# A change to a kernel

A Trainium2 kernel in raw Bass. Each change is traced through the code before it is run; then its result is given, and at the end why.

## The inputs

From the reference program:

~~~python
D_MODEL = 1024
BATCH = 1
SEQ = 512
DEPTH = 1
HGRN_EXPAND = 128
HGRN_WIDTH = D_MODEL
HGRN_HEADS = HGRN_WIDTH // HGRN_EXPAND
HGRN_HEAD_V = HGRN_WIDTH // HGRN_HEADS
HGRN_CHUNK = 16
POOL_WINDOWS = (2, 4, 8, 16)
POOL_GROUPS = len(POOL_WINDOWS)
POOL_WIDTH = D_MODEL
POOL_GROUP_DIM = POOL_WIDTH // POOL_GROUPS
D_FF = 4 * D_MODEL
IN_COLS = 4 * HGRN_WIDTH + POOL_WIDTH + 2 * D_MODEL
DEEPNORM_ALPHA = (2.0 * DEPTH) ** 0.25
DEEPNORM_BETA = (8.0 * DEPTH) ** -0.25
LN_EPS = 1e-5
RMS_EPS = 1e-6
DEPTH_2 = 2
HEAD_DIM = 64
FOX_HEADS = 8
RET_HEADS = 8
FOX_WIDTH = FOX_HEADS * HEAD_DIM
RET_WIDTH = RET_HEADS * HEAD_DIM
EVEN_MIX_WIDTH = FOX_WIDTH + RET_WIDTH
FOX_Q_BLOCK = 128
RET_CHUNK = 128
EVEN_SIZES = (FOX_WIDTH, FOX_WIDTH, FOX_WIDTH, FOX_HEADS, RET_WIDTH, RET_WIDTH, RET_WIDTH, EVEN_MIX_WIDTH)
EVEN_IN = sum(EVEN_SIZES)
EVEN_SPLITS = tuple(int(v) for v in np.cumsum(EVEN_SIZES)[:-1])
NSA_HEADS = 16
NSA_KV_GROUPS = 4
N_BRANCH = 3
CMP_BLOCK = 32
def setup_inputs(seed=0):
    out = dict(first_inputs(seed))
    for name, value in second_inputs(seed + 1).items():
        if name != "x":
            out[name + "_2"] = value
    return out
def setup_inputs(seed=0):
    import zlib
    import numpy as np
    out = dict(_drawn_inputs(seed))
    spreads = {}
    factors = {'lb_logits': 5.079,
     'hgrn_norm_g': 6.294,
     'pool_scale': 3.667,
     'even_b_f_2': 41.875,
     'even_gn_g_2': 2.906,
     'odd_norm_g_2': 3.447,
     'odd_b_gate_2': 7.003,
     'odd_pe_k_2': 8.0,
     'odd_pe_v_2': 3.591}
    for name, (base, spread) in spreads.items():
        noise = np.random.default_rng([zlib.crc32(name.encode()), seed]).standard_normal(out[name].shape)
        drawn = base * np.exp(spread * noise) if base else spread * noise
        out[name] = __import__('jax').numpy.asarray(drawn.astype(out[name].dtype))
    for name, factor in factors.items():
        out[name] = (out[name] * factor).astype(out[name].dtype)
    return out
~~~

## The kernel

This version passes the check below. Parts that the changes do not touch are left out, as marked.

~~~python
from contextlib import ExitStack
import numpy as np
import concourse.bass as bass
from concourse import mybir
F32 = mybir.dt.float32
U32 = mybir.dt.uint32
F16 = mybir.dt.float16
BF16 = mybir.dt.bfloat16
ALU = mybir.AluOpType
ACT = mybir.ActivationFunctionType
AX_X = mybir.AxisListType.X
RMAX = bass.bass_isa.ReduceOp.max
P = 128
SEQ = 512
# ... lines 15 to 26 left out
HD = 64
# ... lines 28 to 86 left out
    both = np.stack([up, dn])
# ... lines 88 to 96 left out
def build(nc, a, out):
# ... lines 98 to 100 left out
    with ctx:
# ... lines 102 to 108 left out
        slab = [sb(f"slab{i}", [P, 8, SEQ]) for i in range(6)]
# ... lines 110 to 112 left out
        ident = sb("ident", [P, P])
# ... lines 114 to 137 left out
        bank = ctx.enter_context(nc.psum_tensor("bank", [P, 8, SEQ], F32))
        ps = [bank[:, i, :] for i in range(8)]
        SA, SB = ps[0:4], ps[4:8]
# ... lines 141 to 145 left out
        def add(key, w, c0, n, tiles=2):
# ... lines 147 to 254 left out
        S = {}
# ... lines 256 to 275 left out
        def s_(name):
            if name in counted:
                return counted[name][0]
            if name not in S:
                S[name] = sem(name)
            return S[name]
        def n_(name, n):
            return n + (counted[name][1] if name in counted else 0)
# ... lines 284 to 348 left out
        ZBANKS = [SA[0], SA[1], SB[0], SB[1]]
# ... lines 350 to 365 left out
        def width(parts):
            t, c = parts[-1]
            return c + (t + 1) * P
# ... lines 369 to 390 left out
        FOX, NSA = Att("fox", 8, 1), Att("nsa", NH, 2)
        for x, each in (("sc", 1), ("dm", 1), ("ex", 1), ("pn", 2), ("tp0", 1), ("tp1", 1), ("te0", 1), ("te1", 1), ("pv", 1), ("y", 0)):
            both = sem("att_" + x)
            counted["fox_" + x] = both, 0
            counted["nsa_" + x] = both, each * len(FOX.steps) or FOX.heads // 2
        SCORE_SLOTS, PROB_SLOTS, TURNED_SLOTS = 2, 4, 4
        TURN_LAG, VALUE_LAG = 3, 4
        TPB = ps[4:6]
# ... lines 399 to 401 left out
        def probs(i, e, w):
            slot = 2 * (i % PROB_SLOTS) + e
            return scr[:, slot, 0:w] if slot < 6 else side[:, (10, 17)[e], 0:w]
# ... lines 405 to 414 left out
        def ret_buffer(m):
            rows = slab[0][:, 3:8, :] if m % 2 else xT[:, 0:5, :]
# ... lines 417 to 424 left out
        own_place = {
            slot_at("qf", 0): (by_rows(slab[1][:, 2:6, :]), f16_rows(slab[1][:, 6:8, :])),
            slot_at("qf", 1): (by_rows(slab[3][:, 0:4, :]), f16_rows(slab[3][:, 4:6, :])),
# ... lines 428 to 449 left out
        def behind(key, slot, distance):
# ... lines 451 to 453 left out
        def _(sp):
            sp.dma_start(wring[:, 0, :, :], stream[0][1]).then_inc(w_in[0], 16)
            for t in range(TT):
                sp.dma_start(res[:, t, :], a["x"][0, t * P:(t + 1) * P, :]).then_inc(x_in[t], 16)
                if t == 0:
                    sp.dma_start(ident[:, :], cd["ident"]).then_inc(ident_in, 16)
            for i, (_, src, n, _) in enumerate(stream):
# ... lines 461 to 469 left out
                for own, key in enumerate(("up2", "dn1")):
                    if stream[i][0] == key:
                        if i == slot_at("up2", 0):
                            sp.wait_ge(s_("o1_mm"), n_("o1_mm", 16))
                        target, quarter = list(own_place)[own], slice(2 * (i - slot_at(key, 0)), 2 * (i - slot_at(key, 0)) + 2)
# ... lines 475 to 478 left out
                if i == NSLOT - 1:
                    for dst, source in const_loads:
                        sp.dma_start(dst, source, allow_slow_non_contiguous=True).then_inc(consts_in, 16)
# ... lines 482 to 484 left out
            for half in range(2):
                sp.wait_ge(s_("rms_f_y"), TT + half)
                c = slice(half * SEQ, (half + 1) * SEQ)
# ... lines 488 to 490 left out
        def _(pool):
            def load_gain(name):
                dst, src = gain[name]
                pool.dma_start(dst, src.to_broadcast([P, DM]).rearrange("p (a n) -> p a n", a=2)).then_inc(s_(name + "_gain"), 16)
            for n in range(NSPLIT):
# ... lines 496 to 525 left out
                if n == split_index("vf", 0):
                    pool.wait_ge(s_("qf_mm"), n_("qf_mm", 4))
                    pool.dma_start(slab[3][:, :, :], cd["decay"].rearrange("p (l n) -> p l n", l=8)).then_inc(s_("decay_in"), 16)
                if n == split_index("ze", 1):
                    pool.wait_ge(s_("frow"), 1)
                    for part in range(3):
                        for e in range(2):
                            if part + e > 0:
                                first = HD * e + 8 * part
                                pool.dma_start(frow_high[first:first + 8, :], frow_parts[part]).then_inc(s_("frow_both"), 16)
                if n == split_index("oe", 2):
                    pool.wait_ge(s_("fox_pv"), len(FOX.steps))
                    load_gain("rms_o")
                    pool.dma_start(side[:, 8, :].bitcast(U32), cd["pick"]).then_inc(s_("nsa_in"), 16)
                    pool.dma_start(side[:, 9, 256:SEQ].bitcast(U32), cd["slope_row"]).then_inc(s_("nsa_in"), 16)
                    pool.dma_start(cdist, cd["cdist"]).then_inc(s_("nsa_in"), 16)
                    pool.dma_start(cmask, cd["cmask"]).then_inc(s_("nsa_in"), 16)
                    for i, x in enumerate("kv"):
                        pool.dma_start(w2[i], a[f"odd_w{x}2_2"][0].rearrange("(k p) n -> p k n", p=P)).then_inc(s_("nsa_in"), 16)
                        for o in range(2):
                            pool.dma_start(petab[i][HD * o:HD * o + HD, :],
# ... lines 547 to 554 left out
        def _(pe):
# ... lines 556 to 564 left out
            def feat_tile(name, w, wcol, src, bank, width=P, second_half=None):
                (wh, wl), (xh, xl) = w, src
                for k in range(KC):
                    if second_half and k == KC // 2:
                        pe.wait_ge(*second_half)
                    pe.matmul(bank, wh[:, k, wcol:wcol + width], xh[:, k, :], start=k == 0, stop=False)
                    pe.matmul(bank, wh[:, k, wcol:wcol + width], xl[:, k, :], start=False, stop=False)
                    mm = pe.matmul(bank, wl[:, k, wcol:wcol + width], xh[:, k, :], start=False, stop=k == KC - 1)
                mm.then_inc(s_(name + "_mm"), 1)
            def feat(name, nm, src, banks, first=0, late=None, nlate=1, before=None, between=None):
                if late:
                    (xh, xl), w = src, [slot(name)]
                    for chunks in (range(KC - nlate), range(KC - nlate, KC)):
                        for n in range(4):
# ... lines 579 to 584 left out
                            (wh, wl), ww, bank = w[n // 2], slice(n % 2 * P, n % 2 * P + P), banks[n][:, :]
# ... lines 586 to 592 left out
                for n in range(first, nm):
                    if n >= 4:
                        pe.wait_ge(s_(name + "_ev"), n_(name + "_ev", n - 3))
# ... lines 596 to 600 left out
            def tok_tile(name, w, t, src, bank):
                tt = slice(t * P, (t + 1) * P)
                for k in range(KC):
                    if name in SPLIT:
                        (wh, wl), (xh, xl) = w, src
                        width = bank.shape[-1]
                        pe.matmul(bank, xh[:, k, tt], wh[:, k, 0:width], start=k == 0, stop=False)
                        pe.matmul(bank, xh[:, k, tt], wl[:, k, 0:width], start=False, stop=False)
                        mm = pe.matmul(bank, xl[:, k, tt], wh[:, k, 0:width], start=False, stop=k == KC - 1)
# ... lines 610 to 612 left out
            def tok(name, nslots, src, banks, width=SLOTW, late=None, nlate=1, between=None):
                if late:
                    w = slot(name)
                    for chunks in (range(KC - nlate), range(KC - nlate, KC)):
                        for t in range(TT):
# ... lines 618 to 621 left out
                            (wh, wl), (xh, xl), tt = w, src, slice(t * P, (t + 1) * P)
                            for k in chunks:
                                pe.matmul(banks[t][:, 0:width], xh[:, k, tt], wh[:, k, 0:width], start=k == 0, stop=False)
                                pe.matmul(banks[t][:, 0:width], xh[:, k, tt], wl[:, k, 0:width], start=False, stop=False)
                                mm = pe.matmul(banks[t][:, 0:width], xl[:, k, tt], wh[:, k, 0:width], start=False, stop=k == KC - 1)
                            if chunks[0] > 0:
                                mm.then_inc(s_(name + "_mm"), 1)
                for s in range(1 if late else 0, nslots):
                    w = slot(name)
                    for t in range(TT):
                        n = s * TT + t
                        if n >= 4:
                            pe.wait_ge(s_(name + "_ev"), n_(name + "_ev", n - 3))
                        if between and not late and n == 2:
                            between()
                        tok_tile(name, w, t, src, banks[n % 4][:, 0:width])
            def turn_tile(name, src, banks, t):
                for h in range(2):
                    n = 2 * t + h
                    if n >= len(banks):
                        pe.wait_ge(s_(name + "_ev"), n_(name + "_ev", n - 3))
                    for j in range(4):
                        mm = pe.transpose(banks[n % len(banks)][:, j * P:(j + 1) * P],
                                          src[:, t, (4 * h + j) * P:(4 * h + j + 1) * P], ident[:, :])
                    mm.then_inc(s_(name + "_mm"), 1)
            def tok_and_norm(name, src, banks, norm, nsrc, nbanks, lag, key, fbanks, late, nlate=1, between=None):
                tok(name, 2, src, banks, late=late, nlate=nlate, between=between)
                w = [slot(name)]
                for t in range(TT):
                    for s in range(2):
                        n = 8 + 2 * t + s
                        pe.wait_ge(s_(name + "_ev"), n_(name + "_ev", n - 3))
# ... lines 654 to 661 left out
                parts = (slice(0, 2 * P), slice(2 * P, 3 * P), slice(3 * P, SEQ))
                tiles = [slice(t * P, (t + 1) * P) for t in range(TT)]
# ... lines 664 to 667 left out
                def projected(s, w, part):
                    pe.wait_ge(s_(norm + "_ev"), n_(norm + "_ev", part.stop // HD))
                    wh, wl = w
                    for m in range(2):
                        for k in range(KC):
                            bank, ww = fbanks[2 * s + m][:, part], slice(m * P, (m + 1) * P)
# ... lines 674 to 676 left out
                        if part.stop == SEQ:
                            mm.then_inc(s_(key + "_mm"), 1)
                if key in OWN:
                    w0, w1 = slot(key), slot(key)
                    pe.wait_ge(s_(name + "_ev"), n_(name + "_ev", 14))
                    projected(0, w0, tiles[0])
                    pe.wait_ge(s_(name + "_ev"), n_(name + "_ev", 16))
# ... lines 684 to 693 left out
                pe.wait_ge(s_(name + "_ev"), n_(name + "_ev", 14))
# ... lines 695 to 737 left out
                if h >= 1:
                    pe.wait_ge(s_("hg_ln"), h)
                pe.matmul(SB[1][:, :], ones[:, :], scr[:, 3 + h % 2, :], start=True, stop=True).then_inc(s_("hg_ss"), 1)
            def attention(A):
                n, steps, N = A.name, A.steps, len(A.steps)
                for i in range(N + VALUE_LAG):
                    if i < N:
                        m, b, parts = steps[i]
                        if i >= SCORE_SLOTS:
                            pe.wait_ge(s_(n + "_ex"), n_(n + "_ex", i - SCORE_SLOTS + 1))
                        for t, c in parts:
                            w = (t + 1) * P
# ... lines 750 to 753 left out
                            w = (t + 1) * P
                            for e in range(2):
                                mm = pe.matmul(scores(i, e)[:, c:c + w], A.q(2 * m + e, t), A.k(2 * m + e, b, w), start=False, stop=t == parts[-1][0])
                        mm.then_inc(s_(n + "_sc"), 1)
                    if TURN_LAG <= i < N + TURN_LAG:
                        s = i - TURN_LAG
                        for e in range(2):
                            pe.wait_ge(s_(n + "_pn"), n_(n + "_pn", 2 * s + e + 1))
                            if s >= 1:
                                pe.wait_ge(s_(n + f"_te{e}"), n_(n + f"_te{e}", s))
                            for j in range(width(steps[s][2]) // P):
                                mm = pe.transpose(TPB[e][:, j * P:(j + 1) * P], probs(s, e, SEQ)[:, j * P:(j + 1) * P], ident[:, :])
                            mm.then_inc(s_(n + f"_tp{e}"), 1)
                    if i >= VALUE_LAG:
                        s = i - VALUE_LAG
                        m, b, parts = steps[s]
                        ob = [OB[m % 2][e * HD:e * HD + HD, :] for e in range(2)]
                        first = b == 0 and parts == TILES[0]
                        if first:
                            if m >= 2:
                                pe.wait_ge(s_(n + "_y"), n_(n + "_y", m - 1))
                            if n == "nsa":
                                for e in range(2):
                                    pe.matmul(ob[e], vcmp[m // 4][:, m // 2 * HD:(m // 2 + 1) * HD], pcmp(2 * m + e), start=True, stop=True, skip_group_check=True)
                        for e in range(2):
                            pe.wait_ge(s_(n + f"_te{e}"), n_(n + f"_te{e}", s + 1))
                        for t, c in parts:
                            for j in range(t + 1):
                                for e in range(2):
                                    mm = pe.matmul(ob[e][:, t * P:(t + 1) * P], A.v(2 * m + e, b, j), turned_probs(s, e)[:, c + j * P:c + (j + 1) * P],
                                                   start=n == "fox" and first and j == 0, stop=True,
                                                   skip_group_check=True)
                        mm.then_inc(s_(n + "_pv"), 1)
            def retention():
                def pair_scores(m):
                    for group, js in enumerate(RET_GROUPS):
                        if m >= 1:
                            pe.wait_ge(s_("rt_ea"), 3 * (m - 1) + group + 1)
                        for j in js:
                            for e in range(2):
                                r = slice(e * HD, e * HD + HD)
                                mm = pe.matmul(ret_scores(e, j), slab[1][r, 4 + m, j * P:(j + 1) * P], slab[1][r, m, j * P:],
                                               start=True, stop=True)
                        mm.then_inc(s_("rt_sc"), 1)
                def values(m):
# ... lines 799 to 804 left out
                    for j in range(TT):
                        for e in range(2):
                            h = 2 * m + e
                            mm = pe.matmul(ps[6][e * HD:e * HD + HD, j * P:], vtok[:, j, 512 + h * HD:512 + (h + 1) * HD],
# ... lines 809 to 832 left out
            def turn_hidden(x):
                pe.wait_ge(s_("hid_tok"), x + 1)
                for m in range(2):
                    mm = pe.transpose(hidden_turned(x)[:, m * NG * NC:(m + 1) * NG * NC], htok[x][:, m * P:(m + 1) * P],
                                      ident[0:NG * NC, 0:NG * NC])
                mm.then_inc(s_("cmp_t"), 1)
            def second_layer(x):
# ... lines 840 to 842 left out
                if x == 0:
                    for o in range(2):
                        for m in range(2):
                            mm = pe.matmul(SA[2][o * HD:o * HD + HD, 0:NG * NC], w2[0][:, m, :], hid[0][:, m, :],
                                           start=m == 0, stop=m == 1)
                else:
                    for g in range(NG):
                        for m in range(2):
                            mm = pe.matmul(SA[3][0:NC, g * HD:(g + 1) * HD], hid[1][:, m, g * NC:(g + 1) * NC], w2[1][:, m, :],
                                           start=m == 0, stop=m == 1)
                mm.then_inc(s_("cmp_mm"), 1)
            def compressed_scores(g):
# ... lines 855 to 857 left out
                else:
                    pe.wait_ge(s_("cs_ev"), 4 * g)
                for hg in range(4):
                    h = 4 * g + hg
                    r = h % 2 * HD
                    for t in range(TT):
                        c = (hg // 2 * TT + t) * NC
                        mm = pe.matmul(SA[2 + hg % 2][:, c:c + NC], NSA.q(h, t), kcmp[r:r + HD, g * NC:(g + 1) * NC],
                                       start=True, stop=True)
                mm.then_inc(s_("cs_mm"), 1)
            def compressed_turn(piece):
                g = piece // 2
                pe.wait_ge(s_("cs_p"), g + 1)
                for n in (2 * piece, 2 * piece + 1):
                    if piece >= 1:
                        pe.wait_ge(s_("ct_ev"), n - 1)
                    for t in range(TT):
                        c = (n % 4 * TT + t) * NC
                        mm = pe.transpose(SB[2 + n % 2][0:NC, t * P:(t + 1) * P], csc[g % 2][:, c:c + NC], ident[:, :])
                    mm.then_inc(s_("ct_mm"), 1)
            def between_gates(m):
# ... lines 879 to 882 left out
                compressed_turn(m - 1)
# ... lines 884 to 939 left out
            for i, (kind, b) in enumerate(MLP):
                banks = (SA, SB)[i % 2]
                if i >= 2:
                    before, bb = MLP[i - 2]
                    pe.wait_ge(s_(f"{before}{bb}_ev"), n_(f"{before}{bb}_ev", 8 if before == "up" else 16))
# ... lines 945 to 956 left out
            feat_tile("fl", w, 0, xhalves, SA[0][0:8, :], width=8)
            pe.wait_ge(s_("vf_ev"), n_("vf_ev", 8))
            feat("qr", 4, xhalves, SB)
            pe.wait_ge(s_("fl_ev"), n_("fl_ev", 1))
            feat("kr", 4, xhalves, SA)
            pe.wait_ge(s_("qr_ev"), n_("qr_ev", 4))
            tok("vr", 2, xhalves, SB)
            pe.wait_ge(s_("kr_ev"), n_("kr_ev", 4))
            feat("ze", 8, xhalves, SA)
            pe.wait_ge(s_("ze_ev"), n_("ze_ev", 8))
            pe.wait_ge(s_("vr_ev"), n_("vr_ev", 8))
            pe.wait_ge(s_("frow_both"), 16 * 5)
            pe.wait_ge(s_("decay_in"), 32)
            attention(FOX)
            pe.wait_ge(s_("fox_y"), 4)
            retention()
            pe.wait_ge(s_("rt_ea"), 12)
# ... lines 974 to 994 left out
            def behind_first_queries():
                second_layer(1)
                tok("gl", 1, xhalves, [SA[0][:, P * t:P * t + P] for t in range(TT)], width=48)
            pe.wait_ge(s_("vw_ev"), n_("vw_ev", 4))
            feat("qo", 8, xhalves, SB, before={1: lambda: turn_hidden(1), 2: behind_first_queries,
                                               5: lambda: compressed_scores(0), 7: lambda: compressed_scores(1)})
            pe.wait_ge(s_("gl_ev"), n_("gl_ev", 1))
            feat("zo", 8, xhalves, ZBANKS, before={m: lambda m=m: between_gates(m) for m in range(1, 8)})
            compressed_turn(7)
            pe.wait_ge(s_("cs_ev"), 16)
            pe.wait_ge(s_("zo_ev"), n_("zo_ev", 8))
            pe.wait_ge(s_("ct_ev"), 16)
            pe.wait_ge(s_("ks_ev"), n_("ks_ev", 2))
            pe.wait_ge(s_("ks_half"), 2)
            pe.wait_ge(s_("kw_ev"), n_("kw_ev", 2))
            pe.wait_ge(s_("kw_half"), 2)
            attention(NSA)
            pe.wait_ge(*out_made("oo", 7))
            tok_and_norm("oo", ohalves["oo"], SA, None, None, None, 0, None, None, out_made("oo", 8))
            assert sum(taken.values()) == len(stream)
        @block.scalar
        def _(act):
            own = counter()
            def ev(name, n, dst, func=ACT.Copy, bank=None, **kw):
                act.wait_ge(s_(name + "_mm"), n_(name + "_mm", n + 1))
                act.activation(dst, bank, func, **kw).then_inc(s_(name + "_ev"), 1)
                act.wait_ge(s_(name + "_ev"), own(s_(name + "_ev")))
# ... lines 1022 to 1073 left out
            def period(key, slot=0):
                high(behind(key, slot, 1))
# ... lines 1076 to 1085 left out
            def following(key, slot=0):
                size_of(behind(key, slot, 2))
# ... lines 1088 to 1249 left out
            def hidden_high(b, q):
# ... lines 1251 to 1254 left out
                rows = slice(2 * q, 2 * q + 2)
# ... lines 1256 to 1292 left out
            for m in range(4):
                ev("qf", m, slab[0][:, m, :], bank=SB[m][:, :], scale=undo_q("qf", m // 2))
                if m == 1:
                    size_of(slot_at("kf", 1))
            for m in range(4):
                if m % 2 == 0:
                    period("kf", m // 2)
                ev("kf", m, slab[0][:, 4 + m, :], bank=SA[m][:, :], scale=undo("kf", m // 2))
# ... lines 1301 to 1335 left out
            for m in range(8):
                if m % 2 == 0:
                    period("ze", m // 2)
                act.wait_ge(s_("ze_mm"), n_("ze_mm", m + 1))
                if m >= 2:
                    act.wait_ge(s_("ze_ev"), n_("ze_ev", m - 1))
                act.activation(scr[:, m % 2, :], SA[m % 4][:, :], ACT.Sigmoid, scale=undo("ze", m // 2)).then_inc(s_("ze_sg"), 1)
                act.wait_ge(s_("ze_sg"), own(s_("ze_sg")))
                if m % 2 == 0:
                    following("ze", m // 2)
            def attention(A):
                n, steps, N = A.name, A.steps, len(A.steps)
                per, pairs = len(TILES) * A.branches, A.heads // 2
                name = {"fox": "oe", "nsa": "oo"}[n]
                highs = {VALUE_LAG + per * (m + 1) + 1: m for m in range(pairs)}
                for i in range(max(highs) + 1):
                    if i in highs:
                        out_high(name, highs[i], A.y(highs[i]), n + "_y", highs[i] + 1)
                    if TURN_LAG <= i < N + TURN_LAG:
                        s = i - TURN_LAG
                        w = width(steps[s][2])
                        if s >= TURNED_SLOTS:
                            act.wait_ge(s_(n + "_pv"), n_(n + "_pv", s - TURNED_SLOTS + 1))
                        for e in range(2):
                            act.wait_ge(s_(n + f"_tp{e}"), n_(n + f"_tp{e}", s + 1))
                            act.activation(turned_probs(s, e)[:, 0:w], TPB[e][:, 0:w], ACT.Copy).then_inc(s_(n + f"_te{e}"), 1)
                    if i < N:
                        parts = steps[i][2]
                        act.wait_ge(s_(n + "_dm"), n_(n + "_dm", i + 1))
                        for e in range(2):
                            if i >= PROB_SLOTS:
                                act.wait_ge(s_(n + f"_tp{e}"), n_(n + f"_tp{e}", i - PROB_SLOTS + 1))
# ... lines 1368 to 1373 left out
            act.wait_ge(s_("ze_ev"), n_("ze_ev", 8))
# ... lines 1375 to 1416 left out
            def block_rows(x, name, m):
# ... lines 1418 to 1420 left out
                act.activation(a2[x][HD:P, 2 * m, 0:SEQ - 1], rows[:, 1:SEQ], ACT.Copy, scale=undo(name, 0)[0:HD, :]).then_inc(s_(name + "_ev"), 1)
                act.wait_ge(s_(name + "_ev"), own(s_(name + "_ev")))
            def keys_twice(x, name, m):
# ... lines 1424 to 1426 left out
                act.activation(kdup[x][HD:P, 2 * m, :], rows, ACT.Copy, scale=undo(name, 0)[0:HD, :]).then_inc(s_(name + "_ev"), 1)
                act.wait_ge(s_(name + "_ev"), own(s_(name + "_ev")))
# ... lines 1429 to 1441 left out
            def compressed_copy(piece):
                for n in (2 * piece, 2 * piece + 1):
                    act.wait_ge(s_("ct_mm"), n + 1)
                    act.activation(pcmp(n), SB[2 + n % 2][0:NC, :], ACT.Copy).then_inc(s_("ct_ev"), 1)
                    act.wait_ge(s_("ct_ev"), own(s_("ct_ev")))
# ... lines 1447 to 1480 left out
            for m in range(8):
# ... lines 1482 to 1488 left out
                if m == 2:
                    act.wait_ge(s_("gl_ev"), n_("gl_ev", 1))
                    act.activation(gates[:, :, :], gates[:, :, :], ACT.Sigmoid).then_inc(s_("gate"), 1)
                    act.wait_ge(s_("gate"), own(s_("gate")))
# ... lines 1493 to 1502 left out
            for m in range(8):
# ... lines 1504 to 1506 left out
                if m >= 2:
                    act.wait_ge(s_("zo_ev"), n_("zo_ev", m - 1))
                act.activation(scr[:, m % 2, :], ZBANKS[m % 4][:, :], ACT.Sigmoid, scale=undo("zo", m // 2)).then_inc(s_("zo_sg"), 1)
# ... lines 1510 to 1521 left out
        def _(dve):
# ... lines 1523 to 1562 left out
            def gated_scale(name):
                c, first = out_column(name), split_index(name, 0)
                dve.wait_ge(s_("out_all"), OUTS.index(name) + 1)
                if name == "oe":
                    dve.scalar_tensor_tensor(xexp[:, c], obound[:, 2:3], float(HD) ** 0.5, obound[:, 1:2], ALU.mult, ALU.max).then_inc(dve_chain, 1)
# ... lines 1568 to 1616 left out
            def after(key, slot=0):
                measure(behind(key, slot, 2))
            def turned_low(name, banks, t):
                i = INPUTS.index(name)
                for h in range(2):
                    n = 2 * t + h
                    dve.wait_ge(s_("x_high"), 8 * (i - (i > 0)) + n + 1)
                    dve.scalar_tensor_tensor(xhalves[1][:, 4 * h:4 * h + 4, t * P:(t + 1) * P],
                                             banks[n % len(banks)][:, :].rearrange("p (j n) -> p j n", j=4), xsc[:, i:i + 1],
                                             xhalves[0][:, 4 * h:4 * h + 4, t * P:(t + 1) * P], ALU.mult,
                                             ALU.subtract).then_inc(s_(name + "_ev"), 1)
            def folded(x):
                return x.rearrange("p (a n) -> p a n", a=2)
            def first_stats(name, t):
                dve.wait_ge(s_(name + "_ev"), n_(name + "_ev", TT + t + 1))
# ... lines 1632 to 1647 left out
            def rms_norm(name, dst, t):
# ... lines 1649 to 1651 left out
                if name == "rms_f" and t == TT - 1:
                    for half in range(2):
                        dve.scalar_tensor_tensor(folded(dst[:, t, :])[:, half, :], folded(res[:, t, :])[:, half, :], stat[:, t, 17:18],
                                                 gain[name][0][:, half, :], ALU.mult, ALU.mult).then_inc(s_(name + "_y"), 1)
# ... lines 1656 to 1658 left out
            def add(name, n, s, t, banks, alpha):
# ... lines 1660 to 1665 left out
                ins.then_inc(s_(name + "_ev"), 1)
# ... lines 1667 to 1689 left out
            def hidden_scale(b):
                dve.wait_ge(s_("hid_rows"), 8 * (b + 1))
                dve.tensor_reduce(xmax[:, b:b + 1], hmax[:, b % 2, :], AX_X, ALU.max).then_inc(s_("hid_max"), 1)
                c = slice(HIDDEN + b, HIDDEN + b + 1)
# ... lines 1694 to 1696 left out
            def hidden_low(b, q):
                dve.wait_ge(s_("hid_high"), 4 * b + q + 1)
                x, (high_half, low_half) = hidden(b)
                rows = slice(2 * q, 2 * q + 2)
                dve.scalar_tensor_tensor(low_half[:, rows, :], x[:, rows, :], xsc[:, HIDDEN + b:HIDDEN + b + 1],
                                         high_half[:, rows, :], ALU.mult, ALU.subtract).then_inc(s_("hid_low"), 1)
            def add_and_norm(name, banks, alpha, ln, rms, dst, nbanks, key):
                for s in range(2):
# ... lines 1705 to 1707 left out
                    for t in range(TT):
                        add(name, 4 * s + t, s, t, banks, alpha)
                        if t == 1:
                            after(name, s)
# ... lines 1712 to 1717 left out
                for t in range(TT):
                    for s in (2, 3):
                        add(name, 8 + 2 * t + s - 2, s, t, banks, alpha)
                    dve.wait_ge(s_(name + "_ev"), n_(name + "_ev", 10 + 2 * t))
                    if ln:
                        if rms and t >= 2:
                            turned_low(rms, nbanks, t - 2)
                        if rms and t >= 1:
                            rms_norm(rms, dst, t - 1)
# ... lines 1727 to 1736 left out
                    else:
# ... lines 1738 to 1742 left out
                        rms_norm(rms, dst, t)
                        if nbanks and t >= 1:
                            turned_low(rms, nbanks, t - 1)
                if rms and ln:
                    rms_norm(rms, dst, TT - 1)
# ... lines 1748 to 1787 left out
            for m in range(8):
# ... lines 1789 to 1794 left out
                for j in range(g + 1):
                    d = 1 << j
                    dst = wpad[j % 2]
                    dve.tensor_tensor(dst[:, CH:], cur[:, CH:], cur[:, CH - d:PADW - d], ALU.add).then_inc(dve_chain, 1)
                    dve.wait_ge(dve_chain, own(dve_chain))
                    cur = dst
# ... lines 1801 to 1805 left out
                if m % 2 == 0:
                    after("pool", g)
            for i in range(4):
                before("gb", i)
                after("gb", i)
            for i in range(4):
                before("f", i)
                after("f", i)
# ... lines 1814 to 1820 left out
            after("wp")
            for m in range(8):
# ... lines 1823 to 1830 left out
                if m % 2 == 1:
                    after("q", m // 2)
# ... lines 1833 to 1845 left out
            for i in range(4):
                before("v", i)
                after("v", i)
# ... lines 1849 to 1949 left out
            for m in range(8):
# ... lines 1951 to 1958 left out
                if m % 2 == 1:
                    after("wa", m // 2)
# ... lines 1961 to 1972 left out
            for i, (kind, b) in enumerate(MLP):
                split_behind = {1: 0, 2: 1, 4: 2, 6: 3}.get(i)
                if kind == "up":
                    if split_behind is not None:
                        hidden_scale(split_behind)
                    for m in range(8):
                        if m % 2 == 0:
                            before(f"up{b}", m // 2)
                        dve.wait_ge(s_(f"up{b}_ev"), n_(f"up{b}_ev", m + 1))
# ... lines 1982 to 1988 left out
                        if m % 2 == 1:
                            after(f"up{b}", m // 2)
# ... lines 1991 to 1997 left out
            def decayed(name, banks, o):
                for m in range(4):
# ... lines 2000 to 2002 left out
                    dve.scalar_tensor_tensor(slab[1][:, o + m, :], banks[m][:, :], undo(name, m // 2), slab[3][:, o + m, :],
                                             ALU.mult, ALU.mult).then_inc(s_(name + "_ev"), 1)
                    if m % 2 == 1:
                        after(name, m // 2)
            measure(slot_at("kf", 1))
            for key, slots in (("kf", 2), ("vf", 2)):
                for i in range(slots):
                    before(key, i)
                    after(key, i)
# ... lines 2012 to 2028 left out
                dve.wait_ge(dve_chain, own(dve_chain))
            dve.tensor_copy(frow_parts[2], frow[2]).then_inc(s_("frow"), 1)
            dve.wait_ge(s_("frow"), own(s_("frow")))
            after("vr", 0)
            before("vr", 1)
            after("vr", 1)
            def silu(name, dst, banks, behind=None):
                for m in range(8):
                    if m % 2 == 0:
                        before(name, m // 2)
                    dve.wait_ge(s_(name + "_sg"), n_(name + "_sg", m + 1))
                    dve.scalar_tensor_tensor(dst[:, m, :], banks[m % 4][:, :], undo(name, m // 2), scr[:, m % 2, :], ALU.mult,
                                             ALU.mult).then_inc(s_(name + "_ev"), 1)
                    if behind and m in behind:
                        behind[m]()
                    if m % 2 == 1:
                        after(name, m // 2)
            dve.tensor_reduce(xmax[:, 1:2], vtok[:, :, 0:512], mybir.AxisListType.XY, ALU.max, apply_absolute_value=True)
            dve.tensor_reduce(xmax[:, 2:3], gng[:, :], AX_X, ALU.max, apply_absolute_value=True)
            def bound_behind(name, row):
                dve.wait_ge(s_(name + "_ev"), n_(name + "_ev", row + 1))
                gate_bound(name, slab[5], row)
            def centre(s):
                dve.wait_ge(s_("vr_ev"), n_("vr_ev", TT * (s + 1)))
                v = vtok[:, :, 512 + s * SLOTW:512 + (s + 1) * SLOTW].rearrange("p t (h d) -> p t h d", d=HD)
                sums = tmin[:, :].rearrange("p (t h) -> p t h", t=TT)
                dve.tensor_reduce(sums, v, AX_X, ALU.add).then_inc(dve_chain, 1)
                dve.wait_ge(dve_chain, own(dve_chain))
                dve.scalar_tensor_tensor(v, sums.unsqueeze(3).to_broadcast([P, TT, 4, HD]), -1.0 / HD, v, ALU.mult,
                                         ALU.add).then_inc(s_("vr_centred"), 1)
                dve.wait_ge(s_("vr_centred"), own(s_("vr_centred")))
            with_each = {m: lambda m=m: bound_behind("ze", m - 1) for m in range(1, 8)}
            with_each[0] = lambda: centre(0)
            with_each[2] = lambda: (bound_behind("ze", 1), centre(1))
            silu("ze", slab[5], SA, with_each)
            bound_behind("ze", 7)
            def attention(A):
                n, steps, N = A.name, A.steps, len(A.steps)
                per, pairs = len(TILES) * A.branches, A.heads // 2
                name = {"fox": "oe", "nsa": "oo"}[n]
                lows = {VALUE_LAG + per * (m + 1) + 2: m for m in range(pairs)}
                for i in range(max(lows) + 1):
                    if i == 6:
# ... lines 2072 to 2074 left out
                    if i < N:
                        dve.wait_ge(s_(n + "_sc"), n_(n + "_sc", i + 1))
                        for t, c in steps[i][2]:
# ... lines 2078 to 2081 left out
                        for part, (t, c) in enumerate(steps[i][2]):
# ... lines 2083 to 2085 left out
                    if 1 <= i < N + 1:
                        s = i - 1
                        dve.wait_ge(s_(n + "_ex"), n_(n + "_ex", s + 1))
                        m, b, parts = steps[s]
                        c = 4 * (s % 4)
                        cols_of = slice(c, c + 2 * len(parts))
                        dve.reciprocal(trec[:, cols_of], tsum[:, cols_of]).then_inc(dve_chain, 1)
                        dve.wait_ge(dve_chain, own(dve_chain))
                        for e in range(2):
                            h = 2 * m + e
                            for part, (t, c) in enumerate(parts):
                                pr = probs(s, e, SEQ)[:, c:c + (t + 1) * P]
                                if n == "fox":
                                    ins = dve.tensor_scalar(pr, pr, pair_stat(trec, s, part, e), None, ALU.mult)
                                else:
                                    ins = dve.tensor_scalar(pr, pr, pair_stat(trec, s, part, e), gates[:, t, 3 * h + 1 + b:3 * h + 2 + b],
                                                            ALU.mult, ALU.mult)
                            ins.then_inc(s_(n + "_pn"), 1)
                    if VALUE_LAG + 1 <= i <= N + VALUE_LAG and (i - VALUE_LAG - 1) % per == per - 1:
                        pair_out(A, (i - VALUE_LAG - 1) // per)
            def pair_out(A, m):
                n = A.name
                dve.wait_ge(s_(n + "_pv"), n_(n + "_pv", len(TILES) * A.branches * (m + 1)))
                ob = OB[m % 2]
                dve.tensor_tensor(A.y(m), ob[:, :], slab[5][:, m, :], ALU.mult).then_inc(s_(n + "_y"), 1)
                dve.wait_ge(s_(n + "_y"), own(s_(n + "_y")))
            def retention_out(m):
# ... lines 2113 to 2115 left out
                dve.scalar_tensor_tensor(scr[:, 4, :], scr[:, m % 2, :], gng[:, m:m + 1], slab[5][:, 4 + m, :], ALU.mult, ALU.mult).then_inc(dve_chain, 1)
# ... lines 2117 to 2119 left out
                dve.tensor_tensor(slab[5][:, 4 + m, :], scr[:, 4, :], root, ALU.mult).then_inc(s_("yr"), 1)
# ... lines 2121 to 2132 left out
            out_low("oe", 4, slab[5][:, 4, :])
            out_low("oe", 5, slab[5][:, 5, :])
            retention_out(2)
            retention_out(3)
            out_low("oe", 6, slab[5][:, 6, :])
            out_low("oe", 7, slab[5][:, 7, :])
            norm_bound("rms_o")
            add_and_norm("oe", SA, 1.0, None, "rms_o", normed, SB, "kc")
            def add_positions(x, name):
                for m in range(2):
                    g = slice(2 * m, 2 * m + 2)
                    dve.wait_ge(s_(name + "_ev"), n_(name + "_ev", m + 1))
                    dve.wait_ge(s_(name + "_half"), m + 1)
                    rows = a2[x][:, g, :]
                    taken = bass.AP(tensor=rows.tensor, offset=rows.offset, ap=[list(rows.ap[0]), [2, 16], [SEQ, 2], [16, NC]])
# ... lines 2148 to 2154 left out
            def second_half(x, name, dst, m, shift):
                dve.wait_ge(s_(name + "_mm"), n_(name + "_mm", m + 1))
                rows = (SA, SB)[x][m][HD:P, :]
                dve.tensor_scalar(dst[0:HD, 2 * m + 1, :], rows, undo(name, 0)[HD:P, :], None, ALU.mult)
                dve.tensor_scalar(dst[HD:P, 2 * m + 1, 0:SEQ - shift], rows[:, shift:SEQ], undo(name, 0)[HD:P, :], None, ALU.mult)                    .then_inc(s_(name + "_half"), 1)
            after("kc")
# ... lines 2161 to 2168 left out
            after("ks")
# ... lines 2170 to 2172 left out
            after("kw")
# ... lines 2174 to 2177 left out
            after("vs")
            before("cv0")
            after("vw")
            before("cv1")
            after("cv1")
            hidden_silu(1)
            before("qo", 0)
            after("qo", 0)
# ... lines 2186 to 2190 left out
            after("gl")
            def compressed_start(g):
                if g == 0:
                    dve.wait_ge(s_("gate"), 1)
# ... lines 2195 to 2199 left out
                for hg in range(4):
                    c = slice(hg * TT * NC, (hg + 1) * TT * NC)
                    dve.scalar_tensor_tensor(csc[b][:, c], cdist, SLOPE[4 * g + hg],
                                             SA[2 + hg % 2][:, hg // 2 * TT * NC:(hg // 2 + 1) * TT * NC], ALU.mult, ALU.add)\
                        .then_inc(s_("cs_ev"), 1)
                    dve.wait_ge(s_("cs_ev"), own(s_("cs_ev")))
                dve.wait_ge(s_("cs_ev"), 4 * g + 4)
# ... lines 2207 to 2228 left out
            for i in range(1, 4):
                before("qo", i)
                after("qo", i)
# ... lines 2232 to 2236 left out
            dve.wait_ge(dve_chain, own(dve_chain))
            dve.tensor_reduce(xmax[0:NC, 2:3], vcmp[0], AX_X, ALU.max, apply_absolute_value=True)
            blocks_behind = {0: lambda: compressed_end(1), 2: lambda: compressed_start(2), 3: lambda: compressed_end(2),
                             4: lambda: compressed_start(3), 5: lambda: compressed_end(3)}
            def behind_gate(m):
                if m in blocks_behind:
                    blocks_behind[m]()
                if m >= 1:
                    bound_behind("zo", m - 1)
            silu("zo", slab[5], ZBANKS, {m: lambda m=m: behind_gate(m) for m in range(8)})
            bound_behind("zo", 7)
            attention(NSA)
            add_and_norm("oo", SA, 1.0, None, "rms_f", res, None, None)
_INS = {
    "x": None, "w_in": None, "lb_logits": None, "hgrn_norm_g": None, "w_a": None, "w_pool": None, "pool_scale": None,
    "w_out": None, "ln1_g": None, "ln1_b": None, "w_up": None, "w_down": None, "ln2_g": None, "ln2_b": None,
    "even_norm_g_2": None, "even_w_in_2": None, "even_b_f_2": None, "even_gn_g_2": None, "even_w_out_2": None,
    "odd_norm_g_2": None, "odd_w_in_2": None, "odd_b_gate_2": None, "odd_pe_k_2": None, "odd_pe_v_2": None,
    "odd_wk1_2": None, "odd_wk2_2": None, "odd_wv1_2": None, "odd_wv2_2": None, "odd_w_out_2": None, "final_g_2": None,
}
def kernel(**inputs):
# ... lines 2258 to 2267 left out
    out = nc.dram_tensor("result", (1, SEQ, DM), F32, kind="ExternalOutput").ap()
# ... lines 2269 to 2271 left out
~~~

## The check

Each version is built for the chip and then run in the instruction-level simulator with its race detector on. The run must end, and the outputs must be finite and agree with the reference within bounds. A version can fail by a data race, a semaphore race, a deadlock, NaN or inf, wrong values, a read of memory that it has not written, or a refusal by the build. The simulator fills memory that was never written with NaN and refuses most reads of bytes that still belong to an earlier tile.

## Change 1, to the kernel above

~~~diff
--- before.py
+++ after.py
@@ -757,13 +757,17 @@
                         mm.then_inc(s_(n + "_sc"), 1)
                     if TURN_LAG <= i < N + TURN_LAG:
                         s = i - TURN_LAG
+                        pe.wait_ge(s_(n + "_pn"), n_(n + "_pn", 2 * s + 2))
+                        if s >= 1:
+                            for e in range(2):
+                                pe.wait_ge(s_(n + f"_te{e}"), n_(n + f"_te{e}", s))
+                        for j in range(width(steps[s][2]) // P):
+                            mm = [None, None]
+                            for e, half in ((0, 0), (1, 1), (0, 1), (1, 0)):
+                                r = slice(half * HD, half * HD + HD)
+                                mm[e] = pe.transpose(TPB[e][:, j * P + half * HD:j * P + half * HD + HD], probs(s, e, SEQ)[r, j * P:(j + 1) * P], ident[r, r])
                         for e in range(2):
-                            pe.wait_ge(s_(n + "_pn"), n_(n + "_pn", 2 * s + e + 1))
-                            if s >= 1:
-                                pe.wait_ge(s_(n + f"_te{e}"), n_(n + f"_te{e}", s))
-                            for j in range(width(steps[s][2]) // P):
-                                mm = pe.transpose(TPB[e][:, j * P:(j + 1) * P], probs(s, e, SEQ)[:, j * P:(j + 1) * P], ident[:, :])
-                            mm.then_inc(s_(n + f"_tp{e}"), 1)
+                            mm[e].then_inc(s_(n + f"_tp{e}"), 1)
                     if i >= VALUE_LAG:
                         s = i - VALUE_LAG
                         m, b, parts = steps[s]
~~~

### Trace

1. The diff has one hunk, in PE `attention(A)`, the block that turns probabilities.
   - The `pn` waits for `e` = 0 and 1 become one wait for `2 * s + 2`.
   - Both `te{e}` waits move in front of all transposes.
   - Each 128x128 transpose becomes two transposes of a 64-partition input, `r` = 0:64 or 64:128, with `ident[r, r]`. They write 64-column halves of `TPB[e]`, which is `ps[4]` or `ps[5]`.
   - The order is (e,half) = (0,0), (1,1), (0,1), (1,0). The `tp0` and `tp1` increments sit on `mm[0]` and `mm[1]` after the `j` loop.

2. Shapes and values. For `j` = 0, `e` = 0, `half` = 0 the input is `probs(s, 0, SEQ)[0:64, 0:128]`, so K = 64 and M = 128. The identity is 64x64, so N = 64, and the output is 128 partitions by columns 0:64. For `half` = 1 the input is partitions 64:128 and the output is columns 64:128. At `j` = 3 the columns are 384:448 and 448:512, inside one 512-column bank. The concatenation equals the old full transpose. Input and identity start at the same partition (0 or 64). `turn_hidden` already uses an identity cut to the input's partition count. Shapes and values give no fault.

3. Are all the bytes read written beforehand? Step `s` has `w = width(steps[s][2])`, and the `j` loop still covers `w // P` blocks. Both halves together read the same 128 partitions as before. DVE issues `ins.then_inc(s_(n + "_pn"), 1)` once per `e`, so 2 at `s` = 0, 4 at `s` = 1 and `2N` at the last. The new wait needs exactly 2, 4 and `2N`. For NSA, `n_` adds `2 * len(FOX.steps)`, matching the `pn` entry of `counted`. The single wait covers both heads.

4. Could the stronger wait in front cause a deadlock? PE trip `i` = 3 has `s` = 0 and needs `pn` = 2. DVE trip 1 makes both increments in one `for e` loop with no wait between them, after `ex` reaches 1. ACT makes that `ex` on trip 0 without any `tp` wait, since `i >= PROB_SLOTS` fails. On trip 4, `s` = 1 needs `te0` = `te1` = 1. ACT trip 3 makes these after `tp0` = `tp1` = 1 from PE trip 3. On a middle trip, `i` = 10, PE needs `te` = 7 from ACT trip 9. ACT there waits for `pv` >= 6 - 4 + 1 = 3, and PE trip 9 has already issued value step 5, so `pv` = 6. The last turn, `i` = N + 2 with `s` = N - 1, needs `te` = N - 1 from ACT trip N + 1. No cycle appears. The `dm` side on DVE is partly left out, but no printed DVE line waits on `tp`.

5. Are the increments placed on the right instructions? After the last `j`, `mm[0]` is the (0,1) transpose and `mm[1]` the (1,0) transpose. Each is the last write of its bank. The earlier (0,0) transpose ran on the other row tile, but the Trainium skill, "TensorE: Matmul & The Clock Gate", states that matmuls complete in program order, so an increment on a later one covers it. Each semaphore rises by one per step, so the ACT waits `s + 1` and `i - PROB_SLOTS + 1` keep their meaning. No semaphore race follows.

6. Can a transpose overwrite `TPB[e]` while ACT still reads it? For `s` >= 1 both `te0` and `te1` must reach `s` before any of the transposes of the step. ACT's `then_inc(s_(n + f"_te{e}"), 1)` sits on the copy that reads the bank, so the read is finished. Closed by those waits. The engine boundary PE against ACT is safe.

7. PE against PE is a different matter. K = 64 at partitions 0:64 occupies the lower rows of the array and K = 64 at 64:128 the upper rows. These are distinct row tiles. Per `j` the sequence is:
   - T1: lower rows into `ps[4]`, columns 0:64.
   - T2: upper rows into `ps[5]`, columns 64:128.
   - T3: upper rows into `ps[4]`, columns 64:128.
   - T4: lower rows into `ps[5]`, columns 0:64.

   T1 and T3 write one bank, all four quadrants, from different row tiles. T2 and T4 do the same in `ps[5]`. The Trainium skill, page "PSUM — Partial Sum Buffer", says that different row tiles cannot access one bank at the same time, that software must synchronize them, and that such writes were measured to raise the collision even though both come from TensorE. Disjoint columns do not help, because the bank is the unit.

8. Does anything order T1 before T3? There is no semaphore wait between them. Neither shares rows with the other. T2 shares rows with T3 but not with T1. The alternation keeps same-bank neighbours one instruction apart. With equal lengths and ordered starts, T3 streams only after T2, which started after T1, so actual overlap may be short or absent. That is a timing argument and not a dependency, and the concurrency of row tiles is what the split relies on. The same pattern recurs between `j` trips: T3 (upper, `ps[4]`) precedes the next T1 (lower, `ps[4]`).

9. Do the other row-tiled matmuls keep to the rule? `ret_scores(e, j)` takes rows `e * HD` with a bank choice by `e`. `compressed_scores` takes rows `h % 2 * HD` into `SA[2 + hg % 2]`, so each row tile has its own bank. `scores(i, e)` is selected by `e` as well; its definition is left out. The old transposes used all 128 rows, so queue order was enough. The new code is the first printed place where two disjoint row tiles share a bank without a wait.

10. Weighing: arithmetic, counts, slot reuse and waits hold. The one fault candidate is the pair T1/T3 (and T2/T4), present from the first FOX turning step with `j` = 0. It would be reported as a PSUM bank conflict, before any wrong value is seen. The remaining doubt is whether the alternated order counts as sufficient separation for the detector. The forecast is a data race on `ps[4]`.

Verdict before the run: it fails with a data race (chance of passing: 37 in 100).

### Result

The version failed with a data race.

~~~text
PsumBankConflict: PSUM bank conflict (core 0): PE WRITE(bank) and the earlier PE WRITE(bank) both use PSUM bank 4, partitions 0-31, and nothing orders them: the earlier instruction is PE instruction #6117 and engine PE is only synchronized with PE instructions through #6104. PSUM collision: two Tensor Engine matmuls from different row tiles (stationary operands at SBUF partitions 0 and 64, tiling mode 64x128) write the same PSUM bank quadrant (partitions 0-127 and 0-127) without ordering. The PE array runs different row tiles of one tiling mode concurrently; on trn2 this is NRT error 1004 (PSUM_COLLISION) at 4 or more fp32 columns per matmul and silently wrong sums at 1-2 columns.
Prior Instruction I-7135 :  PE Matmult wait:S[att_pn]>=2 out=[dt.float32@bank_set+2048:[[4096, 128], [1, 64]]] in=[dt.float32@ident_set:[[128, 64], [1, 64]], dt.float32@scr_set:[[3072, 64], [1, 128]]] start_tensor_calc=True stop_tensor_calc=True is_transpose=True tile_size=(64, 128) tile_position=(0, 0) 
Current Instruction I-7137 :  PE Matmult out=[dt.float32@bank_set+2112:[[4096, 128], [1, 64]]] in=[dt.float32@ident_set+8256:[[128, 64], [1, 64]], dt.float32@scr_set+196608:[[3072, 64], [1, 128]]] start_tensor_calc=True stop_tensor_calc=True is_transpose=True tile_size=(64, 128) tile_position=(64, 0) 
~~~

## Trying a fix

Step 7 found it: PE I-7135 (tile_position (0, 0), offset 2048) and PE I-7137 (tile_position (64, 0), offset 2112) are its T1 and T3 in PSUM bank 4, unordered. A repair must put a completion wait between row tiles per bank; doubled `tp` counts provide one without another semaphore.

~~~diff
--- before.py
+++ after.py
@@ -390,5 +390,5 @@
                 return slab[5][:, m, :]
         FOX, NSA = Att("fox", 8, 1), Att("nsa", NH, 2)
-        for x, each in (("sc", 1), ("dm", 1), ("ex", 1), ("pn", 2), ("tp0", 1), ("tp1", 1), ("te0", 1), ("te1", 1), ("pv", 1), ("y", 0)):
+        for x, each in (("sc", 1), ("dm", 1), ("ex", 1), ("pn", 2), ("tp0", 2), ("tp1", 2), ("te0", 1), ("te1", 1), ("pv", 1), ("y", 0)):
             both = sem("att_" + x)
             counted["fox_" + x] = both, 0
@@ -762,11 +762,16 @@
                             for e in range(2):
                                 pe.wait_ge(s_(n + f"_te{e}"), n_(n + f"_te{e}", s))
-                        for j in range(width(steps[s][2]) // P):
+                        for turn in range(2):
                             mm = [None, None]
-                            for e, half in ((0, 0), (1, 1), (0, 1), (1, 0)):
-                                r = slice(half * HD, half * HD + HD)
-                                mm[e] = pe.transpose(TPB[e][:, j * P + half * HD:j * P + half * HD + HD], probs(s, e, SEQ)[r, j * P:(j + 1) * P], ident[r, r])
-                        for e in range(2):
-                            mm[e].then_inc(s_(n + f"_tp{e}"), 1)
+                            for j in range(width(steps[s][2]) // P):
+                                for e in range(2):
+                                    half = (e + turn) % 2
+                                    r = slice(half * HD, half * HD + HD)
+                                    mm[e] = pe.transpose(TPB[e][:, j * P + half * HD:j * P + half * HD + HD], probs(s, e, SEQ)[r, j * P:(j + 1) * P], ident[r, r])
+                            for e in range(2):
+                                mm[e].then_inc(s_(n + f"_tp{e}"), 1)
+                            if turn == 0:
+                                for e in range(2):
+                                    pe.wait_ge(s_(n + f"_tp{e}"), n_(n + f"_tp{e}", 2 * s + 1))
                     if i >= VALUE_LAG:
                         s = i - VALUE_LAG
@@ -1362,5 +1367,5 @@
                             act.wait_ge(s_(n + "_pv"), n_(n + "_pv", s - TURNED_SLOTS + 1))
                         for e in range(2):
-                            act.wait_ge(s_(n + f"_tp{e}"), n_(n + f"_tp{e}", s + 1))
+                            act.wait_ge(s_(n + f"_tp{e}"), n_(n + f"_tp{e}", 2 * s + 2))
                             act.activation(turned_probs(s, e)[:, 0:w], TPB[e][:, 0:w], ACT.Copy).then_inc(s_(n + f"_te{e}"), 1)
                     if i < N:
@@ -1369,5 +1374,5 @@
                         for e in range(2):
                             if i >= PROB_SLOTS:
-                                act.wait_ge(s_(n + f"_tp{e}"), n_(n + f"_tp{e}", i - PROB_SLOTS + 1))
+                                act.wait_ge(s_(n + f"_tp{e}"), n_(n + f"_tp{e}", 2 * (i - PROB_SLOTS + 1)))
                             for part, (t, c) in enumerate(parts):
                                 cc = slice(c, c + (t + 1) * P)
~~~

In each pass one row tile owns each bank; the wait for `2 * s + 1` orders the swap, and the `te` waits order the next step behind ACT's copies. ACT waits for `2 * s + 2`, and probability reuse for twice the old count. NSA starts at `2 * len(FOX.steps)`. The wait on PE's own increments cannot form a cycle. The main risk is a left-out line that waits on the old `tp` count, which seems unlikely. Chance of passing: 88 in 100.

The patched version passed the check.

The run confirms that a completion wait between the row tiles cures the fault; the patched version was not run on a chip. Such a wait is not the only repair, as "must" suggested: a separate bank for each row tile, or full-height transposes as before, would also keep the rule. All T1 and T2 blocks of a step now precede the swap, so the patch gives up overlap between the two passes, while two row tiles in separate banks stay free to overlap within each. The wait, the regrouped passes and the doubled counts were run only together, and that no left-out line waits on the old `tp` count was a guess.

## Why change 1 failed

The rule is in the message and in the Trainium skill, "PSUM — Partial Sum Buffer": different row tiles of one tiling mode run concurrently and must not write one bank × quadrant at the same time, and software must synchronise them. Before the change each transpose used all 128 rows, so there was one row tile and queue order sufficed.

On a chip. A chip is exposed too: the skill page measured error 1004 at four or more fp32 columns, and here there are 64. Whether this alternating order overlaps long enough to collide is not run.

The trace in hindsight. The forecast was right. Step 7 decided it, with the shapes that step 2 counted. Step 8's doubt, that alternation might separate the pair, is settled for the checker: it demands a dependency. For a chip the timing stays open. Step 9 rested on left-out definitions of `scores` and `ret_scores`, and step 4 partly on left-out `ex` and `dm` lines. The patched version keeps the regrouped `pn` and `te` waits and passes, so they bring no fault that this check finds.

To carry over. When full-height transposes or matmuls are split into partition halves, list for each PSUM bank the row tiles that write it. Two different row tiles of one tiling mode that write one bank × quadrant need a real wait or an explicit drain between them, even with disjoint columns and another matmul or transpose issued in between. Where each row tile writes its own bank, this hazard does not arise.
